# A change to a kernel

A Trainium2 kernel in Tile. Each change is traced through the code before it is run; then its result is given, and at the end why.

## The inputs

From the reference program:

~~~python
D_MODEL = 1024
BATCH = 1
SEQ = 512
DEPTH = 2
N_MEM = 256
XA_HEADS = 4
XA_HD = D_MODEL // XA_HEADS
W_A = D_MODEL
H_A = 8
HD_A = W_A // H_A
CONV_A = 4
C_RG = 8.0
W_B = D_MODEL // 2
POOL_WINDOWS = (2, 4, 8, 16)
G_B = len(POOL_WINDOWS)
HD_B = W_B // G_B
IN_AB = 2 * W_A + W_B
OUT_AB = W_A + W_B
CONV_C = 31
D_FF = 3 * D_MODEL
CONV_F = 3
EPS = 1e-6
N_EVEN = (DEPTH + 1) // 2
N_ODD = DEPTH // 2
kernel_name = "hybrid_rglru_pool_conformer_xattn_convffn"
~~~

The reference program's inputs, by name, type and shape:

~~~text
x: float32 [1, 512, 1024]
mem: float32 [1, 256, 1024]
ab_norm: float32 [1, 1024]
ab_w_in: float32 [1, 1024, 2560]
a_conv_w: float32 [1, 4, 1024]
a_conv_b: float32 [1, 1024]
a_gate_x_w: float32 [1, 8, 128, 128]
a_gate_x_b: float32 [1, 1024]
a_gate_a_w: float32 [1, 8, 128, 128]
a_gate_a_b: float32 [1, 1024]
a_lambda: float32 [1, 1024]
b_group_w: float32 [1, 4, 128, 128]
b_group_b: float32 [1, 512]
b_scale: float32 [1, 512]
ab_w_out: float32 [1, 1536, 1024]
c_norm: float32 [1, 1024]
c_w_pw1: float32 [1, 1024, 2048]
c_b_pw1: float32 [1, 2048]
c_dw_w: float32 [1, 31, 1024]
c_dw_b: float32 [1, 1024]
c_ln_g: float32 [1, 1024]
c_ln_b: float32 [1, 1024]
c_w_pw2: float32 [1, 1024, 1024]
c_b_pw2: float32 [1, 1024]
xa_norm: float32 [2, 1024]
xa_mem_norm: float32 [2, 1024]
xa_wq: float32 [2, 1024, 1024]
xa_wk: float32 [2, 1024, 1024]
xa_wv: float32 [2, 1024, 1024]
xa_wo: float32 [2, 1024, 1024]
f_norm: float32 [2, 1024]
f_w_up: float32 [2, 1024, 6144]
f_dw_w: float32 [2, 3, 3072]
f_dw_b: float32 [2, 3072]
f_w_down: float32 [2, 3072, 1024]
final_norm: float32 [1024]
~~~

## The kernel

This version passes the check below. Parts that the changes do not touch are left out, as marked.

~~~python
# ... lines 1 to 4 stand in the diff
from concourse import mybir
from concourse._compat import with_exitstack
from concourse.masks import make_identity
F32 = mybir.dt.float32
F32R = mybir.dt.float32r
AF = mybir.ActivationFunctionType
ALU = mybir.AluOpType
P = 128
T = 512
H = T // 2
D = 1024
C = D // P
M = 256
HEADS = 4
D_FF = 3 * D
CF = D_FF // P
# ... lines 21 to 29 stand in the diff
N_POOL = [4] * 7 + [0]
LAG = 5
KE = 4
ORDER = (0, 4, 1, 5, 2, 6, 3, 7)
B11, B21, B22, D1, N2, T3, T4 = range(7)
WINDOWS = (2, 4, 8, 16)
_PARAMS = [
    ("xa_mem_norm", 2 * C), ("ab_norm", C), ("a_conv_w", 4 * C), ("a_conv_b", C), ("a_gate_x_b", C), ("a_gate_a_b", C),
    ("a_lambda", C), ("b_group_b", 4), ("b_scale", 4), ("c_norm", C), ("c_b_pw1", 2 * C),
    ("c_dw_w", (TAPS - 4 * min(PE_GROUPS)) * C), ("c_dw_b", C), ("c_ln_g", C), ("c_ln_b", C), ("c_b_pw2", C),
    ("xa_norm", 2 * C), ("f_norm", 2 * C), ("f_dw_w", 6 * CF),
    ("f_dw_b", 2 * CF), ("final_norm", C), ("c_dw_pe", 32 * C),
]
_COL = {}
_n = 0
for _name, _w in _PARAMS:
# ... lines 46 to 75 stand in the diff
        uid[0] += 1
        return f"{s}_{uid[0]}"
    def act_r():
        return act.tile([P, T], F32R, tag="act", name=nm("act"))
    def act_f():
        return act.tile([P, T], F32, tag="act", name=nm("actf"))
    def big_f():
        return Room.pool.tile([P, 2 * T], F32, tag="big", name=nm("big"))
    def big_r():
        return Room.pool.tile([P, 2 * T], F32R, tag="big", name=nm("bigr"))
    def tmp_f(n=T):
        return tmp.tile([P, n], F32, tag="tmp", name=nm("tmp"))
    def main_ps():
        return psum.tile([P, T], F32, tag="mm", name=nm("mm"))
    def aux_ps():
        return aux.tile([P, T], F32, tag="aux", name=nm("aux"))
    wide = [True, 0]
    def mm_ps():
        wide[1] += 1
# ... lines 95 to 131 stand in the diff
            hi = wp.tile([P, D], F32R, tag="whi", name=nm("whi"))
            lo = wp.tile([P, D], F32R, tag="wlo", name=nm("wlo"))
            n = D // parts
            for i in range(0, D, n):
                split(raw[:, i : i + n], hi[:, i : i + n], lo[:, i : i + n], eng)
        return hi, lo
    def split(src, hi=None, lo=None, eng=None):
        hi = act_r() if hi is None else hi
        lo = act_r() if lo is None else lo
        A.activation(hi, src, AF.Copy)
        (eng or V).tensor_tensor(lo, src, hi.bitcast(F32), op=ALU.subtract)
# ... lines 143 to 151 stand in the diff
            hi, lo, i = hi[i // T], lo[i // T], i % T
        return hi[:, i : i + n], lo[:, i : i + n]
    class Norm:
        due = None
        def __init__(self, gain):
            self.gain, self.x, self.ss, self.n = gain, [None] * C, None, 0
        def feed(self, c):
            g = col(self.gain[0], self.gain[1] + c)
            hi, lo = act_r(), act_r()
            A.activation(hi, X[c], AF.Copy, scale=g)
            self.last = V.scalar_tensor_tensor(lo, X[c], g, hi.bitcast(F32), op0=ALU.mult, op1=ALU.subtract)
            self.x[c] = (hi, lo)
            sq = tmp_f()
            A.activation(sq, X[c], AF.Square)
            if self.ss is None:
# ... lines 167 to 174 left out
    class Forms:
        def __init__(self, gain):
            self.gain, self.x, self.ss, self.n, self.raw = gain, [None] * 4, None, 0, [None] * C
        def feed(self, c):
# ... lines 179 to 182 left out
            hi, lo = self.x[j]
# ... lines 184 to 211 left out
        def form(self, f, j):
            hi, lo = self.x[j]
            return hi[:, f], lo[:, f]
    class Scaled:
        def __init__(self, gain):
            self.gain, self.x, self.ss = gain, [None] * C, None
# ... lines 218 to 223 left out
        def scale(self):
            self.r = spread_scale(self.ss, onesf)
        def split(self, c):
            f = act_f()
            V.scalar_tensor_tensor(f, X[c], col(self.gain[0], self.gain[1] + c), self.r, op0=ALU.mult, op1=ALU.mult)
            self.x[c] = split(f)
    def mean_all(s, n=T):
        hi, lo = split(s, act_r()[:, :n], act_r()[:, :n])
        ps = stat_ps()
        PE.matmul(ps[:, :n], ones, hi, start=True, stop=False)
        PE.matmul(ps[:, :n], ones, lo, start=False, stop=True)
        return ps
    def rstd(s, n=T, keep=False):
        return scale_of(mean_all(s, n), n, keep)
    def quarters(ps, xs):
# ... lines 239 to 246 stand in the diff
        A.activation(f, ps, AF.Copy)
        PE.matmul(out, fourth, f, start=True, stop=True)
        return out
    def scale_of(ps, n=T, keep=False):
        sd = tmp_f(n)
        A.activation(sd, ps[:, :n], AF.Sqrt, bias=eps)
        r = small.tile([P, n], F32, tag="rs" if keep else "r", name=nm("r"), bufs=1 if keep else 2)
        V.reciprocal(r, sd)
        return r
    def spread_scale(s, weight):
        ps = stat_ps()
        for j in range(4):
            PE.matmul(ps[:, j : j + 1], s[:, j * P : (j + 1) * P], weight[:, :1], start=True, stop=True)
        rt = small.tile([P, 4], F32, tag="rtok", name=nm("rtok"), bufs=2)
        A.activation(rt, ps[:, :4], AF.Sqrt, bias=eps)
        V.reciprocal(rt, rt)
# ... lines 263 to 268 left out
        PE.matmul(out, unit, d, start=True, stop=True)
        return out
    def project(w, i, xs):
        ps = mm_ps()
        for k in range(C):
            mm3(ps, blk(w, k * P), xs[k], k == 0, k == C - 1)
        if Norm.due:
            Norm.due.r = rstd(Norm.due.ss)
            Norm.due = None
        return ps
    def project_all(ws, xs):
        ps = [mm_ps() for _ in ws]
        for k in range(C):
            for w, p in zip(ws, ps):
                mm3(p, blk(w, k * P), xs[k], k == 0, k == C - 1)
        return ps
    class Memory:
        r = rt = None
        def __init__(self, layer, eng=None, load=True):
            self.layer, self.eng = layer, eng
            self.m = [big_f(), big_f()]
# ... lines 290 to 296 stand in the diff
                at = slice(j * M, (j + 1) * M)
                g = col("xa_mem_norm", self.layer * C + h * 4 + j)
                A.activation(hi[:, at], self.m[h][:, at], AF.Copy, scale=g)
                V.scalar_tensor_tensor(
                    lo[:, at], self.m[h][:, at], g, hi[:, at].bitcast(F32), op0=ALU.mult, op1=ALU.subtract
                )
            self.xs[h] = hi, lo
        def outputs(self):
            self.k = [(big_r(), big_r()) for _ in range(2)]
            self.v = [(big_r(), big_r()) for _ in range(2)]
        def stats(self):
            sq = [self.m[0], self.m[1]]
            for h in range(2):
                A.activation(sq[h], self.m[h], AF.Square)
            s = sq[0]
            V.tensor_tensor(s, s, sq[1], op=ALU.add)
# ... lines 313 to 321 left out
        def chunk(self, c, at=0, n=M):
# ... lines 323 to 335 left out
        def values(self, nh, ready=()):
            ps = [mm_ps(), mm_ps()]
            for kp in range(4):
                w = ready[kp] if kp < len(ready) else self.piece(nh * 4 + kp)
                for i in range(2):
                    k = 2 * kp + i
                    for kc in range(2):
                        mm3(ps[kc], self.chunk(k, kc * P, P), blk(w, i * T, T), k == 0, k == C - 1)
            if Memory.rt is None:
                self.stats()
            for kc in range(2):
                hi, lo = blk(self.v[kc], nh * T, T)
                r = Memory.rt[:, kc : kc + 1]
                A.activation(hi, ps[kc], AF.Copy, scale=r)
                V.scalar_tensor_tensor(lo, ps[kc], r, hi.bitcast(F32), op0=ALU.mult, op1=ALU.subtract)
    def attention(layer, norm, mem, nxt):
        q, o, es, ps, acc = [None] * C, [None] * C, {}, {}, {}
# ... lines 353 to 357 left out
        def scores(h):
            es[h] = []
            for half in range(2):
# ... lines 361 to 374 left out
                for j in range(2):
                    A.activation(
                        e[:, j * M : (j + 1) * M], ps[:, j * M : (j + 1) * M], AF.Exp,
                        bias=mx[:, j : j + 1], scale=1.0 / 16.0, accum_out=sm[:, j : j + 1],
# ... lines 379 to 434 left out
        for n in range(3):
            back(n, range(6, C))
        for n in range(3, C):
# ... lines 438 to 459 stand in the diff
                load(p[:, 1], gate[:, T:])
                load(p[:, 0], value[:, T:])
                load(s1, value[:, :T])
                load(a11, gate[:, :T])
                load(a12, gate[:, T:])
                load(a22, value[:, T:])
                G.dma_start(s3, value[:, :T], accum_op=ALU.add)
# ... lines 467 to 473 stand in the diff
        def up(c):
            w = weights(c)
            x, wps, yps = aux_ps()[:, :H], main_ps()[:, :H], main_ps()[:, :H]
            def product(ps, a, f, first, last):
# ... lines 478 to 484 stand in the diff
            product(x, "a11", B11, True, False)
            copy(s1, x)
            product(wps, "s1", D1, True, False)
# ... lines 488 to 497 left out
            g = tmp.tile([P, T + 4], F32, tag="h", name=nm("h"), bufs=3)[:, 2:]
            G.memset(g[:, :2], 0.0)
            V.tensor_tensor(g[:, 2 + H :], wps, s2, op=ALU.add)
            V.tensor_tensor(g[:, 2 : 2 + H], yps, s1, op=ALU.add)
            V.tensor_tensor(g[:, 2:], g[:, 2:], norm.r, op=ALU.mult)
            y = tmp_f()
            dw = lambda j: col("f_dw_w", (layer * 3 + j) * CF + c)
            A.activation(y, g[:, 2:], AF.Identity, scale=dw(2), bias=col("f_dw_b", layer * CF + c))
            for j in (1, 0):
                V.scalar_tensor_tensor(y, g[:, j : j + T], dw(j), y, op0=ALU.mult, op1=ALU.add)
            A.activation(y, y, AF.Gelu_apprx_tanh)
            G.tensor_tensor(y, y, norm.r, op=ALU.mult)
            G.tensor_tensor(s5, s5, s3, op=ALU.subtract)
            V.scalar_tensor_tensor(y[:, :H], x, -1.0, y[:, :H], op0=ALU.mult, op1=ALU.mult)
# ... lines 512 to 527 stand in the diff
                    for k in range(GC):
                        mm3(ps, blk(w, k * 2 * P + i * P), ys[g * GC + k], k == 0, k == GC - 1)
                    V.tensor_tensor(X[n], X[n], ps, op=ALU.add)
                    if g == NG - 1:
                        nxt.feed(n)
        for g in range(NG):
# ... lines 534 to 538 left out
        if nxt:
            mem = Memory(1)
            mem.operand(0)
            mem.operand(1)
            mem.outputs()
# ... lines 544 to 548 left out
    def finish(y):
        w = [load_w(I["wdown"][(2 * NG - 1) * (C // 2) + j]) for j in range(C // 2)]
        for t, n_t in ((0, 2 * P), (2 * P, 2 * P)):
            blocks = n_t // P
            ss, st, gained = None, stat_ps(), []
            for n in range(C):
# ... lines 555 to 567 left out
                gained.append(g)
            for j in range(blocks):
                for s, first in ((ss, True), (sq, False)):
                    PE.matmul(st[:, j : j + 1], s[:, j * P : (j + 1) * P], onesf[:, :1], start=first, stop=not first)
            r = small.tile([P, 4], F32, tag="rtok", name=nm("rtok"), bufs=2)
            A.activation(r[:, :blocks], st[:, :blocks], AF.Sqrt, bias=eps)
            V.reciprocal(r[:, :blocks], r[:, :blocks])
            for j in range(blocks):
                o = big_f()
                for h in range(2):
                    ps = mm_ps() if j else aux_ps()
                    for c in range(4):
                        PE.transpose(ps[:, c * P : (c + 1) * P], gained[4 * h + c][:, j * P : (j + 1) * P], ident)
                    half = o[:, h * T : (h + 1) * T]
                    if h:
# ... lines 583 to 589 stand in the diff
        def load_in(kind, c):
            at = {"gate": 0, "rec": C, "pool": 2 * C}[kind]
            return load_w(I["win"][at + c])
        def rec(c, xr):
            ps = project(load_in("rec", c), c, norm.x)
            A.activation(xr, ps, AF.Identity, scale=col("a_conv_w", 3 * C + c), bias=col("a_conv_b", c))
            for s in (1, 2, 3):
                V.scalar_tensor_tensor(
                    xr[:, s:], ps[:, : T - s], col("a_conv_w", (3 - s) * C + c), xr[:, s:], op0=ALU.mult, op1=ALU.add
                )
            return split(xr)
        def gates(b, xr, xs):
            if b % 2 == 0:
                gw[b // 2] = load_w(I["wgates"][b // 2])
# ... lines 604 to 611 left out
            for i in range(2):
                at, c = slice(i * T, (i + 1) * T), 2 * b + i
# ... lines 614 to 616 left out
            for i in range(2):
                at = slice(i * T, (i + 1) * T)
# ... lines 619 to 623 left out
            for i in range(2):
                at = slice(i * T, (i + 1) * T)
# ... lines 626 to 635 left out
        def pool(g):
# ... lines 637 to 641 left out
            s, step = z, 1
            while step < w:
                new = tmp_f(T + 16)
                at = 2 * step - 1
                G.tensor_tensor(new[:, at:], s[:, at:], s[:, at - step : T + 16 - step], op=ALU.add)
                s, step = new, 2 * step
# ... lines 648 to 665 left out
        def sm8():
            return small.tile([P, C], F32, tag="sm8", name=nm("sm8"))
        nl, e, s, s2, acc = sm8(), sm8(), sm8(), sm8(), sm8()
        V.tensor_scalar(nl, lam, -1.0, None, op0=ALU.mult)
        V.tensor_tensor(e, lam, nl, op=ALU.max)
        A.activation(e, e, AF.Exp, scale=-1.0)
        V.tensor_scalar(s, e, 2.0, None, op0=ALU.add)
        V.reciprocal(s, s)
        V.tensor_tensor(s, s, e, op=ALU.mult)
        V.tensor_tensor(s2, s, s, op=ALU.mult)
# ... lines 676 to 678 left out
        V.scalar_tensor_tensor(acc, acc, 1.0, s, op0=ALU.add, op1=ALU.mult)
        V.tensor_scalar(nl, nl, 0.0, None, op0=ALU.max)
        lc = small.tile([P, C], F32, tag="lc", name="lc", bufs=1)
        V.scalar_tensor_tensor(lc, acc, 2.0, nl, op0=ALU.mult, op1=ALU.add)
# ... lines 683 to 686 left out
        at = _COL["a_gate_x_b"]
# ... lines 688 to 731 left out
        wide[0] = False
    def conformer(norm, nxt, mem, parked):
        fold = small.tile([P, 32], F32, tag="fold", name="fold", bufs=1)
        V.tensor_reduce(fold, ident.rearrange("p (a b) -> p a b", b=4), axis=mybir.AxisListType.X, op=ALU.add)
        hs, outs = [None] * C, []
        def gate(c, psb):
            b = tmp_f()
            A.activation(b, psb, AF.Sigmoid, bias=col("c_b_pw1", C + c))
            return b
        def pieces(c):
            return load_w(I["pw1"][C + c], V if c == 2 else G), load_w(I["pw1"][c], G)
        def glu(c, w):
            b = gate(c, project(w[0], c, norm.x))
            gated(c, b, project(w[1], c, norm.x))
        def gated(c, b, psa):
            h = tmp.tile([P, T + 4], F32, tag="h", name=nm("h"), bufs=3)
            G.memset(h[:, :4], 0.0)
# ... lines 749 to 758 stand in the diff
        def spread(c):
            n = 4 * PE_GROUPS[c]
            taps[c] = big_f()[:, : n * 32].rearrange("p (a b) -> p a b", b=32)
            first = _COL["c_dw_pe"] + c * 32
            w = par[:, first : first + n]
            G.tensor_tensor(
                taps[c], fold.unsqueeze(1).broadcast_to([P, n, 32]), w.unsqueeze(2).broadcast_to([P, n, 32]), op=ALU.mult
            )
        def conv_pe(c):
            accs[c] = aux_ps()
            def tile(g, j):
                s = 4 * g
                return PE.matmul(
# ... lines 772 to 782 stand in the diff
            first = 4 * PE_GROUPS[c]
            for s in range(first, first + N_POOL[c]):
                if s == first:
                    G.memset(z[:, :s], 0.0)
                    A.activation(z[:, s:], h[:, : T - s], AF.Copy, scale=tap(s, c))
                else:
                    f = tmp_f()
                    A.activation(f[:, s:], h[:, : T - s], AF.Copy, scale=tap(s, c))
                    G.tensor_tensor(z[:, s:], z[:, s:], f[:, s:], op=ALU.add)
            for i, s in enumerate(range(first + N_POOL[c], TAPS)):
                V.scalar_tensor_tensor(ps[:, s:], h[:, : T - s], tap(s, c), ps[:, s:], op0=ALU.mult, op1=ALU.add)
                if i == LAG and pend:
                    merge(*pend.pop())
            if pend:
                merge(*pend.pop())
            pend.append((c, z, ps))
        def merge(c, z, ps):
            if N_POOL[c]:
                V.scalar_tensor_tensor(z, ps, col("c_dw_b", c), z, op0=ALU.add, op1=ALU.add)
            else:
                A.activation(z, ps, AF.Identity, bias=col("c_dw_b", c))
            outs.append(z)
            if c % 4 == 3:
                quarters(mu, outs)
        pend, taps = [], [None] * C
        accs = [None] * C
        w = [load_w(I["pw1"][n]) for n in (C, 0, C + 1, 1)]
# ... lines 810 to 820 stand in the diff
        gated(0, gate(0, ps[0]), ps[1])
        gated(1, gate(1, ps[2]), project(w[3], 1, norm.x))
        mu = stat_ps()
        w = pieces(2)
        for c in range(C):
# ... lines 826 to 831 left out
            elif 1 < c < C - 1:
                glu(c + 1, w)
                if c < C - 2:
                    w = pieces(c + 2)
# ... lines 836 to 842 stand in the diff
                mem.eng = G
# ... lines 844 to 850 stand in the diff
                V.tensor_tensor(outs[c], outs[c], mean, op=ALU.subtract)
                sqs.append(tmp_f())
                A.activation(sqs[c], outs[c], AF.Square)
                if c % 4 == 3:
                    quarters(var, sqs)
            f = tmp_f()
            A.activation(f, var, AF.Copy)
            r = spread_scale(f, fourth)
            xs = []
            for c in range(C):
                V.tensor_tensor(outs[c], outs[c], r, op=ALU.mult)
# ... lines 862 to 868 stand in the diff
            for n in range(KE + 1, C):
                mem.keys(n)
        wide[0] = True
        def finish(n, ps):
            V.scalar_tensor_tensor(X[n], ps, col("c_b_pw2", n), X[n], op0=ALU.add, op1=ALU.add)
            nxt.feed(n)
        w = [load_w(I["pw2"][n]) for n in range(3)]
        for n, ps in enumerate(project_all(w, xs)):
            finish(n, ps)
        for n in range(3, C):
            finish(n, project(load_w(I["pw2"][n], G), n, xs))
        wide[0] = False
# ... lines 881 to 894 stand in the diff
    ready.append(load_w(raw=raw[1]))
    mem.outputs()
    mem.values(0, ready)
    for c in range(C):
        n0.feed(c)
    mem.values(1)
    n0.scale()
    for n in range(C):
        mem.keys(n)
# ... lines 904 to 906 left out
    mixer(n0, n1)
    attention(0, n1, mem, n2)
    mem, parked = ffn(0, n2, n3)
# ... lines 910 to 915 stand in the diff
def _pairs(w, rows):
    k, n = w.shape
    g = k // (rows * P)
    return w.reshape(g, rows, P, n // (2 * P), 2 * P).transpose(0, 3, 2, 1, 4).reshape(g, n // (2 * P), P, rows * 2 * P)
def _layout(inputs):
    a = {k: np.asarray(v) for k, v in inputs.items()}
    params = []
    w = np.concatenate([np.zeros((1, D), np.float32), a["c_dw_w"][0]])[::-1].reshape(8, 4, C, 4, 32)[:, ::-1]
    a["c_dw_w"] = a["c_dw_w"][:, : TAPS - 4 * min(PE_GROUPS)]
    a["c_dw_pe"] = w.transpose(2, 0, 3, 4, 1)
    for name, width in _PARAMS:
        params.append(a[name].reshape(width, P).T)
    wout = a["ab_w_out"][0]
    wout = np.concatenate([wout[: D // 2], wout[D:], wout[D // 2 : D]], axis=0)
    wv = a["xa_wv"].reshape(2, 4, 2, P, 2, T).transpose(0, 4, 1, 3, 2, 5).reshape(2 * C, P, D)
# ... lines 931 to 953 left out
def kernel(**inputs):
# ... lines 955 to 957 left out
    arrays, args = {}, {}
    for name, a in _layout(inputs).items():
        a = np.ascontiguousarray(a)
        arrays[f"in_{name}"] = a
        args[name] = nc.dram_tensor(f"in_{name}", a.shape, mybir.dt.from_np(a.dtype), kind="ExternalInput").ap()
# ... lines 963 to 967 left out
~~~

## The check

Each version is built for the chip and then run in the instruction-level simulator with its race detector on. The run must end, and the outputs must be finite and agree with the reference within bounds. A version can fail by a data race, a semaphore race, a deadlock, NaN or inf, wrong values, a read of memory that it has not written, or a refusal by the build. The simulator fills memory that was never written with NaN and refuses most reads of bytes that still belong to an earlier tile. Tile gives a tile its slot at its first write; tiles of one tag take their slots in the order in which the code first writes them, while other ready work may be reordered; a deadlock over slots is found when the kernel is built.

## Change 1, to the kernel above

~~~diff
--- before.py
+++ after.py
@@ -1,4 +1,6 @@
-from contextlib import ExitStack
+import bisect
+import heapq
+from contextlib import ExitStack, contextmanager
 import numpy as np
 import concourse.bass as bass
 import concourse.tile as tile
@@ -21,9 +23,9 @@
 NG = 6
 GC = CF // NG
 EPS = 1e-6
-AHEAD = 100
-AHEAD_LOAD = 250
-URGENT = 600
+FIFO_TAGS = ("mm", "aux", "stat", "raw", "whi", "wlo", "h")
+DUE_TAGS = ("act",)
+PE_WINDOW = 60
 C_RG = 8.0
 TAPS = 31
 PE_GROUPS = [3] * 7 + [8]
@@ -46,30 +48,401 @@
     _COL[_name] = _n
     _n += _w
 NPAR = _n
+_REGIONS = {}
+class Tiled:
+    def __init__(self, pool, shape, dtype, tag, name, psum, real=None):
+        self.pool, self.shape, self.dtype, self.tag, self.name, self.psum = pool, list(shape), dtype, tag, name, psum
+        self.actual = real
+        self.reads, self.writes, self.nodes = [], [], []
+    def real(self):
+        if self.actual is None:
+            self.actual = self.pool.make(self)
+        return self.actual
+class View:
+    def __init__(self, tile, steps=()):
+        self.tile, self.steps = tile, steps
+    def _step(self, *step):
+        return View(self.tile, self.steps + (step,))
+    def __getitem__(self, at):
+        return self._step("at", at if isinstance(at, tuple) else (at,))
+    def rearrange(self, pattern, **sizes):
+        return self._step("rearrange", pattern, tuple(sorted(sizes.items())))
+    def unsqueeze(self, axis):
+        return self._step("unsqueeze", axis)
+    def broadcast_to(self, shape):
+        return self._step("broadcast_to", tuple(shape))
+    def bitcast(self, dtype):
+        return self._step("bitcast", dtype)
+    def window(self, n):
+        return self._step("window", n)
+    def real(self):
+        ap = self.tile.real()
+        for kind, *a in self.steps:
+            if kind == "at":
+                ap = ap[a[0]]
+            elif kind == "rearrange":
+                ap = ap.rearrange(a[0], **dict(a[1]))
+            elif kind == "window":
+                ap = ap.unsqueeze(1).broadcast_to([ap.shape[0], a[0], ap.shape[1]])
+                dims = [list(d) for d in ap.ap]
+                dims[1][0] = 1
+                ap = bass.AP(ap.tensor, ap.offset, dims)
+            elif kind == "broadcast_to":
+                ap = ap.broadcast_to(list(a[0]))
+            else:
+                ap = getattr(ap, kind)(*a)
+        return ap
+    def region(self):
+        key = (tuple(self.tile.shape), repr(self.steps))
+        if key not in _REGIONS:
+            rows = self.tile.shape[0]
+            rest = self.tile.shape[1:]
+            cols = np.broadcast_to(np.arange(int(np.prod(rest))).reshape(rest), [rows] + list(rest))
+            part = np.broadcast_to(np.arange(rows).reshape([rows] + [1] * len(rest)), cols.shape)
+            extra = 0
+            for kind, *a in self.steps:
+                if kind == "at":
+                    cols, part = cols[a[0]], part[a[0]]
+                elif kind == "rearrange":
+                    sizes = dict(a[1])
+                    if a[0] == "p (a b) -> p a b":
+                        n = cols.shape[1]
+                        s = (sizes["a"], n // sizes["a"]) if "a" in sizes else (n // sizes["b"], sizes["b"])
+                        cols, part = (x.reshape((x.shape[0],) + s) for x in (cols, part))
+                    else:
+                        assert a[0] == "p a b -> p (a b)", a[0]
+                        cols, part = (x.reshape(x.shape[0], -1) for x in (cols, part))
+                elif kind == "unsqueeze":
+                    cols, part = np.expand_dims(cols, a[0]), np.expand_dims(part, a[0])
+                elif kind == "broadcast_to":
+                    cols, part = np.broadcast_to(cols, a[0]), np.broadcast_to(part, a[0])
+                elif kind == "window":
+                    extra = a[0] - 1
+            flags = np.zeros(int(np.prod(rest)) + extra, bool)
+            row = cols[0].ravel()
+            for e in range(extra + 1):
+                flags[row + e] = True
+            mask = int.from_bytes(np.packbits(flags, bitorder="little").tobytes(), "little")
+            _REGIONS[key] = int(part.min()), int(part.max()), mask, cols.shape
+        return _REGIONS[key]
+    @property
+    def shape(self):
+        return list(self.region()[3])
+class Pool:
+    def __init__(self, rec, name, bufs, psum=False, open_pool=None, real=None):
+        self.rec, self.name, self.bufs, self.psum, self.actual, self.open_pool = rec, name, bufs, psum, real, open_pool
+        self.caps = {}
+    def tile(self, shape, dtype, tag, name, bufs=None):
+        self.caps.setdefault(tag, bufs or self.bufs)
+        return View(Tiled(self, shape, dtype, tag, name, self.psum))
+    def make(self, t):
+        if self.actual is None:
+            self.actual = self.open_pool()
+        return self.actual.tile(t.shape, t.dtype, tag=t.tag, name=t.name, bufs=self.caps[t.tag])
+class Node:
+    def __init__(self, index, eng):
+        self.index, self.eng, self.calls, self.us, self.tail = index, eng, [], 0.0, 0.0
+        self.table = None
+        self.before, self.after = set(), set()
+        self.start = self.end = None
+class Engine:
+    def __init__(self, rec, name, actual):
+        self.rec, self.name, self.actual = rec, name, actual
+    def __getattr__(self, method):
+        return lambda *args, **how: self.rec.call(self, method, args, how)
+class Recorder:
+    HOP = 0.15
+    WIRE = 0.85 / (256 * 1024)
+    LAND = 2.0
+    def __init__(self, tc):
+        self.tc, self.nc = tc, tc.nc
+        self.nodes, self.tiles, self.open = [], [], None
+        nc = tc.nc
+        self.V, self.A, self.G, self.PE, self.SP = (
+            Engine(self, n, a)
+            for n, a in (("DVE", nc.vector), ("ACT", nc.scalar), ("POOL", nc.gpsimd), ("PE", nc.tensor), ("SP", nc.sync))
+        )
+    @contextmanager
+    def atomic(self):
+        assert self.open is None
+        self.open = False
+        yield
+        self.open = None
+    def call(self, eng, method, args, how):
+        if self.open:
+            node = self.open
+            assert node.eng == eng.name
+        else:
+            node = Node(len(self.nodes), eng.name)
+            self.nodes.append(node)
+            if self.open is False:
+                self.open = node
+        writes = [args[0]] + ([how["accum_out"]] if "accum_out" in how else [])
+        reads = [a for a in list(args[1:]) + [v for k, v in how.items() if k != "accum_out"] if isinstance(a, View)]
+        for v in reads:
+            self.touch(node, v, False)
+        for v in writes:
+            if isinstance(v, View):
+                self.touch(node, v, True)
+        node.calls.append((eng.actual, method, args, how))
+        self.cost(node, eng.name, method, args, how, reads)
+        return node
+    def touch(self, node, v, write):
+        t = v.tile
+        lo, hi, mask, _ = v.region()
+        if t.psum:
+            lo, hi, mask = 0, 127, 1
+        if not t.nodes:
+            self.tiles.append(t)
+        if not t.nodes or t.nodes[-1] is not node:
+            t.nodes.append(node)
+        def meets(e):
+            return e[0] <= hi and lo <= e[1] and e[2] & mask
+        for e in t.writes + (t.reads if write else []):
+            if meets(e) and e[3] is not node:
+                node.before.add(e[3])
+        if write:
+            keep = lambda e: not (lo <= e[0] and e[1] <= hi and (e[2] & mask) == e[2])
+            t.writes = [e for e in t.writes if keep(e)]
+            t.reads = [e for e in t.reads if keep(e)]
+            t.writes.append((lo, hi, mask, node))
+        else:
+            t.reads.append((lo, hi, mask, node))
+    def cost(self, node, eng, method, args, how, reads):
+        out = args[0]
+        n = int(np.prod((reads[0] if not isinstance(out, View) else out).shape[1:]))
+        if method == "dma_start":
+            src = out if isinstance(out, View) else reads[0]
+            node.tail += self.WIRE * 4 * n * src.shape[0]
+            node.us += {"SP": 0.06, "ACT": 0.06, "POOL": 1.1}[eng]
+        elif eng == "PE":
+            if method == "transpose":
+                node.us += 0.115
+            elif out.shape[0] == 32:
+                node.us += 0.43 / 4
+            else:
+                plain = args[1].tile.dtype == F32
+                node.us += max(0.11, 0.0135 + n / 2400.0) * (4 if plain and n > 128 else 1)
+        elif eng == "ACT":
+            wide = max([n] + [int(np.prod(r.shape[1:])) for r in reads[:1]])
+            node.us += 0.2 + wide * 0.00083
+            if isinstance(how.get("scale"), View) or isinstance(how.get("bias"), View):
+                node.us += 0.08 + 0.08 * isinstance(how.get("bias"), View)
+            if "accum_out" in how:
+                node.us += 0.2
+            f = args[2]
+            if f not in (AF.Copy, AF.Identity, AF.Square):
+                node.table = f
+        elif eng == "DVE":
+            wide = max([n] + [int(np.prod(r.shape[1:])) for r in reads[:1]])
+            if method == "reciprocal":
+                node.us += 0.15 + wide * 0.00625
+            elif method == "tensor_tensor_scan":
+                node.us += 0.2 + wide * 0.0025
+            elif method in ("memset", "tensor_scalar"):
+                node.us += 0.07 + wide * 0.00105
+            else:
+                node.us += 0.18 + wide * 0.00107
+        else:
+            node.us += 0.08 + n * (0.00236 if method != "memset" else 0.001)
+    def plan(self):
+        nodes = self.nodes
+        for o in nodes:
+            for b in o.before:
+                b.after.add(o)
+        ideal = 0.0
+        for o in nodes:
+            o.ideal = None
+            if o.eng == "PE":
+                o.ideal = ideal
+                ideal += o.us
+        end = ideal
+        for t in self.tiles:
+            t.first = t.nodes[0]
+        for o in nodes:
+            o.makes = []
+        for t in self.tiles:
+            t.first.makes.append(t)
+        def late(extra):
+            for o in reversed(nodes):
+                due = end if o.ideal is None else o.ideal + o.us
+                for a in list(o.after) + extra.get(o, []):
+                    due = min(due, a.due - self.HOP - (o.tail + self.LAND if o.tail else 0.0))
+                o.due = due - 1.15 * o.us
+        def turn(t):
+            return (t.first.due if t.tag in DUE_TAGS else 0.0, t.first.index)
+        late({})
+        tags = {}
+        for t in self.tiles:
+            tags.setdefault((id(t.pool), t.tag), []).append(t)
+        extra = {}
+        for (_, tag), ts in tags.items():
+            ts.sort(key=lambda t: turn(t))
+            if tag in FIFO_TAGS:
+                cap = ts[0].pool.caps[tag]
+                for t, u in zip(ts, ts[cap:]):
+                    for o in t.nodes:
+                        if o.index < u.first.index:
+                            extra.setdefault(o, []).append(u.first)
+        late(extra)
+        queue = {}
+        for k, ts in tags.items():
+            ts.sort(key=lambda t: turn(t))
+            for i, t in enumerate(ts):
+                t.ticket, t.key = i, k
+            queue[k] = [list(range(len(ts))), ts[0].pool.caps[ts[0].tag]]
+        rooms = []
+        for t in self.tiles:
+            if t.pool.open_pool and t.pool not in rooms:
+                rooms.append(t.pool)
+        rooms.sort(key=lambda p: p.name)
+        left_in = {p: sum(1 for t in self.tiles if t.pool is p) for p in rooms}
+        wait = {o: len(o.before) for o in nodes}
+        users = {t: len(t.nodes) for t in self.tiles}
+        ready = {e: [] for e in ("PE", "ACT", "DVE", "POOL", "SP")}
+        free = dict.fromkeys(ready, 0.0)
+        events = [0.0]
+        soon = []
+        done = 0
+        wire, table, now = 0.0, None, 0.0
+        count = 0
+        def rank(o):
+            return o.index if o.eng == "PE" else o.due
+        for o in nodes:
+            if not wait[o]:
+                heapq.heappush(soon, (0.0, o.index, "ready", o))
+        finished = []
+        pe_next = [o for o in nodes if o.eng == "PE"]
+        head = 0
+        while done < len(nodes):
+            while soon and soon[0][0] <= now + 1e-9:
+                _, _, what, o = heapq.heappop(soon)
+                if what == "ready":
+                    bisect.insort(ready[o.eng], (rank(o), o.index, o))
+                elif what == "end":
+                    for t in set(o.touched):
+                        users[t] -= 1
+                        if not users[t]:
+                            queue[t.key][1] += 1
+                            if t.pool in left_in:
+                                left_in[t.pool] -= 1
+            for e, r in ready.items():
+                if free[e] > now + 1e-9:
+                    continue
+                while head < len(pe_next) and pe_next[head].start is not None:
+                    head += 1
+                for i, (_, _, o) in enumerate(r):
+                    if e == "PE" and head < len(pe_next) and o.index > pe_next[min(head + PE_WINDOW, len(pe_next) - 1)].index:
+                        break
+                    need = {}
+                    ok = True
+                    for t in o.makes:
+                        q = queue[t.key]
+                        need[t.key] = need.get(t.key, 0) + 1
+                        if q[1] < need[t.key] + bisect.bisect_left(q[0], t.ticket):
+                            ok = False
+                            break
+                        if t.pool in left_in and any(left_in[p] for p in rooms[: rooms.index(t.pool)]):
+                            ok = False
+                            break
+                    if not ok:
+                        continue
+                    us = o.us
+                    if o.table is not None and o.table != table:
+                        us += 1.28
+                        table = o.table
+                    o.start = now
+                    free[e] = now + us
+                    o.end = now + us
+                    if o.tail:
+                        wire = max(wire, o.end) + o.tail
+                        o.end = wire + self.LAND
+                    for t in o.makes:
+                        queue[t.key][0].remove(t.ticket)
+                        queue[t.key][1] -= 1
+                    del r[i]
+                    done += 1
+                    heapq.heappush(soon, (o.end, o.index, "end", o))
+                    for a in o.after:
+                        wait[a] -= 1
+                        a.at = max(getattr(a, "at", 0.0), o.end + (0.0 if a.eng == o.eng and not o.tail else self.HOP))
+                        if not wait[a]:
+                            heapq.heappush(soon, (a.at, a.index, "ready", a))
+                    break
+            later = [f for f in free.values() if f > now + 1e-9]
+            if soon:
+                later.append(max(soon[0][0], now + 1e-6))
+            if done < len(nodes):
+                if not later:
+                    raise RuntimeError(
+                        f"the plan stands still at {now:.1f} with {len(nodes) - done} left: "
+                        + "; ".join(
+                            f"{e} {[(o.calls[0][1], str(getattr(o.calls[0][2][0], 'tile', None) and o.calls[0][2][0].tile.name), [(t.tag, t.ticket, queue[t.key][0][:2], queue[t.key][1]) for t in o.makes]) for _, _, o in r[:3]]}"
+                            for e, r in ready.items() if r
+                        )
+                    )
+                now = min(later)
+        self.span = max(o.end for o in nodes)
+        return sorted(nodes, key=lambda o: (o.start, o.index))
+    def run(self):
+        for o in self.nodes:
+            o.touched = []
+        for t in self.tiles:
+            for o in t.nodes:
+                o.touched.append(t)
+        traced = self.nc.cur_bb.bb.instructions
+        last, taken = {}, {}
+        real = lambda a: a.real() if isinstance(a, View) else a
+        def follow(i, j):
+            self.tc.add_manual_dep(
+                i, j.name,
+                mybir.DependencyInfo(mybir.DependencyClass.NoSync, mybir.DependencyReason.DATA), reason="plan",
+            )
+        for o in self.plan():
+            n = len(traced)
+            for eng, method, args, how in o.calls:
+                getattr(eng, method)(*[real(a) for a in args], **{k: real(v) for k, v in how.items()})
+            for i in traced[n:]:
+                if i.engine in last:
+                    follow(i, last[i.engine])
+                last[i.engine] = i
+            for t in o.makes:
+                if t.key in taken and taken[t.key].engine != traced[n].engine:
+                    follow(traced[n], taken[t.key])
+                taken[t.key] = traced[n]
 @with_exitstack
 def trunk(ctx: ExitStack, tc: tile.TileContext, I: dict, out: bass.AP):
     nc = tc.nc
-    V, A, G, PE = nc.vector, nc.scalar, nc.gpsimd, nc.tensor
-    cpool = ctx.enter_context(tc.tile_pool(name="const", bufs=1))
-    xpool = ctx.enter_context(tc.tile_pool(name="x", bufs=1))
-    act = ctx.enter_context(tc.tile_pool(name="act", bufs=32))
-    wp = ctx.enter_context(tc.tile_pool(name="w", bufs=4))
-    tmp = ctx.enter_context(tc.tile_pool(name="tmp", bufs=8))
-    small = ctx.enter_context(tc.tile_pool(name="small", bufs=8))
-    psum = ctx.enter_context(tc.tile_pool(name="ps", bufs=5, space=bass.MemoryType.PSUM))
-    stat = ctx.enter_context(tc.tile_pool(name="stat", bufs=1, space=bass.MemoryType.PSUM))
-    aux = ctx.enter_context(tc.tile_pool(name="aux", bufs=2, space=bass.MemoryType.PSUM))
+    rec = Recorder(tc)
+    V, A, G, PE, SP = rec.V, rec.A, rec.G, rec.PE, rec.SP
+    cpool = Pool(rec, "const", 1, real=ctx.enter_context(tc.tile_pool(name="const", bufs=1)))
+    xpool = Pool(rec, "x", 1, real=ctx.enter_context(tc.tile_pool(name="x", bufs=1)))
+    act = Pool(rec, "act", 32, real=ctx.enter_context(tc.tile_pool(name="act", bufs=32)))
+    wp = Pool(rec, "w", 4, real=ctx.enter_context(tc.tile_pool(name="w", bufs=4)))
+    tmp = Pool(rec, "tmp", 8, real=ctx.enter_context(tc.tile_pool(name="tmp", bufs=8)))
+    small = Pool(rec, "small", 8, real=ctx.enter_context(tc.tile_pool(name="small", bufs=8)))
+    psum = Pool(
+        rec, "ps", 5, True, real=ctx.enter_context(tc.tile_pool(name="ps", bufs=5, space=bass.MemoryType.PSUM))
+    )
+    stat = Pool(
+        rec, "stat", 1, True, real=ctx.enter_context(tc.tile_pool(name="stat", bufs=1, space=bass.MemoryType.PSUM))
+    )
+    aux = Pool(
+        rec, "aux", 2, True, real=ctx.enter_context(tc.tile_pool(name="aux", bufs=2, space=bass.MemoryType.PSUM))
+    )
     class Room:
         stack = None
         pool = None
         count = 0
     def room(kind, bufs):
-        if Room.stack is not None:
-            Room.stack.close()
-        Room.stack = ExitStack()
         Room.count += 1
-        Room.pool = Room.stack.enter_context(tc.tile_pool(name=f"{kind}{Room.count}", bufs=bufs))
-    ctx.callback(lambda: Room.stack.close())
+        name = f"{kind}{Room.count}"
+        def open_pool():
+            if Room.stack is not None:
+                Room.stack.close()
+            Room.stack = ExitStack()
+            return Room.stack.enter_context(tc.tile_pool(name=name, bufs=bufs))
+        Room.pool = Pool(rec, f"{Room.count}{kind}", bufs, open_pool=open_pool)
     room("big", 15)
     uid = [0]
     def nm(s):
@@ -95,37 +468,38 @@
         return aux_ps() if wide[0] and wide[1] % 7 in (2, 5) else main_ps()
     def stat_ps():
         return stat.tile([P, T], F32, tag="stat", name=nm("stat"))
-    eps = cpool.tile([P, 1], F32, tag="eps", name="eps")
-    G.memset(eps, EPS)
+    def const(tag, shape, dtype, fill=None):
+        v = cpool.tile(shape, dtype, tag=tag, name=tag, bufs=1)
+        if fill is not None:
+            nc.gpsimd.memset(v.tile.real(), fill)
+        return v
+    eps = const("eps", [P, 1], F32, EPS)
     A.activation(small.tile([P, 1], F32, tag="warm", name="warm", bufs=1), eps, AF.Copy)
-    par = cpool.tile([P, NPAR], F32, tag="par", name="par")
+    par = const("par", [P, NPAR], F32)
     A.dma_start(par[:, : 3 * C], I["params"][:, : 3 * C])
     xall = xpool.tile([P, C, T], F32, tag="x", name="x")
     X = [xall[:, c] for c in range(C)]
     def col(name, i=0):
         j = _COL[name] + i
         return par[:, j : j + 1]
-    onesf = cpool.tile([P, P], F32, tag="onesf", name="onesf")
-    G.memset(onesf, 1.0 / D)
-    fourth = cpool.tile([P, P], F32, tag="fourth", name="fourth")
-    G.memset(fourth, 1.0 / 32)
-    unit = cpool.tile([P, P], F32, tag="unit", name="unit")
-    G.memset(unit, 1.0)
-    ones = cpool.tile([P, P], F32R, tag="ones", name="ones")
+    onesf = const("onesf", [P, P], F32, 1.0 / D)
+    fourth = const("fourth", [P, P], F32, 1.0 / 32)
+    unit = const("unit", [P, P], F32, 1.0)
+    ones = const("ones", [P, P], F32R)
     V.tensor_copy(ones, onesf)
     idle = stat_ps()
     for _ in range(14):
         PE.matmul(idle[:, :P], onesf, onesf, start=True, stop=True)
-    ident = cpool.tile([P, P], F32, tag="ident", name="ident")
-    make_identity(nc, ident)
-    invt = cpool.tile([P, 16], F32, tag="invt", name="invt")
+    ident = const("ident", [P, P], F32)
+    make_identity(nc, ident.tile.real())
+    invt = const("invt", [P, 16], F32)
     for t in range(16):
-        G.memset(invt[:, t : t + 1], 1.0 / (t + 1))
-    def load_w(src=None, eng=None, raw=None, parts=1, ahead=AHEAD, park=False):
-        with tc.high_priority(0 if raw is not None else ahead):
+        nc.gpsimd.memset(invt.tile.real()[:, t : t + 1], 1.0 / (t + 1))
+    def load_w(src=None, eng=None, raw=None, parts=1, park=False):
+        if True:
             if raw is None:
                 raw = wp.tile([P, D], F32, tag="raw", name=nm("raw"), bufs=3)
-                nc.sync.dma_start(raw, src)
+                SP.dma_start(raw, src)
             if park:
                 both = [split(raw[:, i : i + T], None, None, eng) for i in (0, T)]
                 return [b[0] for b in both], [b[1] for b in both]
@@ -143,9 +517,10 @@
         return hi, lo
     def mm3(ps, w, x, first, last, chain=False):
         (wh, wl), (xh, xl) = w, x
-        PE.matmul(ps, wh, xh, start=first, stop=False, skip_group_check=chain)
-        PE.matmul(ps, wh, xl, start=False, stop=False, skip_group_check=chain)
-        PE.matmul(ps, wl, xh, start=False, stop=last, skip_group_check=chain)
+        with rec.atomic():
+            PE.matmul(ps, wh, xh, start=first, stop=False, skip_group_check=chain)
+            PE.matmul(ps, wh, xl, start=False, stop=False, skip_group_check=chain)
+            PE.matmul(ps, wl, xh, start=False, stop=last, skip_group_check=chain)
     def blk(w, i, n=P):
         hi, lo = w
         if isinstance(hi, list):
@@ -239,8 +614,8 @@
         def quarter(j):
             n = len(xs) - 4 + j
             return PE.matmul(ps[32 * j : 32 * j + 32], onesf[:, :32], xs[n], start=n < 4, stop=n >= 4)
-        with tc.issue_after(quarter(3).ins):
-            for j in range(3):
+        with rec.atomic():
+            for j in range(4):
                 quarter(j)
     def total(ps, out):
         f = tmp_f()
@@ -290,7 +665,7 @@
             self.xs = [None, None]
             if load:
                 for h in range(2):
-                    nc.sync.dma_start(self.m[h], I["mem"][h])
+                    SP.dma_start(self.m[h], I["mem"][h])
         def operand(self, h):
             hi, lo = big_r(), big_r()
             for j in range(4):
@@ -438,22 +813,17 @@
             back(n, range(C))
     def ffn(layer, norm, nxt):
         ys = {}
-        chain, spare = [], []
+        spare = []
         def half(src):
             if not spare:
                 hi = wp.tile([P, D], F32R, tag="whi", name=nm("whi"))
                 lo = wp.tile([P, D], F32R, tag="wlo", name=nm("wlo"))
                 spare.extend([(hi[:, T:], lo[:, T:]), (hi[:, :T], lo[:, :T])])
             return split(src, *spare.pop())
-        def load(out, src):
-            if chain:
-                with tc.issue_after(chain.pop().ins):
-                    chain.append(nc.sync.dma_start(out, src))
-            else:
-                chain.append(nc.sync.dma_start(out, src))
+        load = SP.dma_start
         def weights(c):
             gate, value = (I["wup"][(layer * 2 + i) * CF + c] for i in range(2))
-            with tc.high_priority(AHEAD_LOAD):
+            if True:
                 p = wp.tile([P, 2, T], F32, tag="raw", name=nm("raw"), bufs=3)
                 s3, s1, a11, a12, a22 = [act_f() for _ in range(5)]
                 load(s3, gate[:, :T])
@@ -467,7 +837,7 @@
                 G.dma_start(p[:, 1], value[:, T:], accum_op=ALU.add)
                 G.dma_start(s1, value[:, T:], accum_op=ALU.add)
                 G.dma_start(p, s3.unsqueeze(1).broadcast_to([P, 2, T]), accum_op=ALU.add)
-            with tc.high_priority(AHEAD):
+            if True:
                 s2, s4 = p[:, 0], p[:, 1]
                 return dict((n, half(b)) for n, b in zip(
                     ("a11", "s1", "s2", "s4", "s3", "a12", "a22"), (a11, s1, s2, s4, s3, a12, a22)))
@@ -478,7 +848,7 @@
                 for j in range(4):
                     mm3(ps, blk(w[a], j * P), norm.form(f, j), first and j == 0, last and j == 3, True)
             def copy(out, ps, scale=1.0):
-                with tc.high_priority(URGENT):
+                if True:
                     A.activation(out, ps, AF.Copy, scale=scale)
             s, t = tmp_f(), tmp_f()
             s1, s2, s3, s5 = s[:, :H], s[:, H:], t[:, :H], t[:, H:]
@@ -512,16 +882,16 @@
             V.tensor_tensor(y[:, H:], s5, y[:, H:], op=ALU.mult)
             ys[c] = split(y)
         def down_weights(g, j):
-            with tc.high_priority(AHEAD_LOAD):
+            if True:
                 halves = [act_f(), act_f()]
                 for i in range(2):
                     load(halves[i], I["wdown"][(layer * NG + g) * (C // 2) + j][:, i * T : (i + 1) * T])
-            with tc.high_priority(AHEAD):
+            if True:
                 w = [half(h) for h in halves]
                 return [h for h, l in w], [l for h, l in w]
         def down(g, js=range(C // 2)):
             for j in js:
-                w = load_w(I["wdown"][(layer * NG + g) * (C // 2) + j]) if g == NG - 1 else down_weights(g, j)
+                w = down_weights(g, j)
                 for i in range(2):
                     n = 2 * j + i
                     ps = mm_ps()
@@ -583,7 +953,7 @@
                         A.activation(half, ps, AF.Copy, scale=r[:, j : j + 1])
                     else:
                         V.tensor_scalar(half, ps, r[:, j : j + 1], None, op0=ALU.mult)
-                    (A if h else nc.sync).dma_start(out[t // P + j][:, h * T : (h + 1) * T], half)
+                    (A if h else SP).dma_start(out[t // P + j][:, h * T : (h + 1) * T], half)
     def mixer(norm, nxt):
         gw = {}
         h_of, y = [None] * C, [None] * (C + 4)
@@ -749,10 +1119,7 @@
             V.scalar_tensor_tensor(h[:, 4:], psa, col("c_b_pw1", c), b, op0=ALU.add, op1=ALU.mult)
             stacked = [act_f() for _ in range(4)]
             for j in range(4):
-                v = h[32 * j : 32 * j + 32, 1 : 1 + T].unsqueeze(1).broadcast_to([32, 4, T])
-                dims = [list(d) for d in v.ap]
-                dims[1][0] = 1
-                nc.sync.dma_start(stacked[j], bass.AP(v.tensor, v.offset, dims))
+                SP.dma_start(stacked[j], h[32 * j : 32 * j + 32, 1 : 1 + T].window(4))
             hs[c] = h[:, 4:], stacked
         def tap(s, c):
             return col("c_dw_w", (TAPS - 1 - s) * C + c)
@@ -772,11 +1139,10 @@
                     accs[c][32 * j : 32 * j + 32, s:], taps[c][:, 4 * g + j], hs[c][1][j][:, : T - s],
                     start=s == 0, stop=g == PE_GROUPS[c] - 1,
                 )
-            with tc.issue_after(tile(0, 3).ins):
-                for g in range(PE_GROUPS[c]):
-                    for j in range(3 if g == 0 else 4):
-                        last = tile(g, j)
-            return last
+            for g in range(PE_GROUPS[c]):
+                with rec.atomic():
+                    for j in range(4):
+                        tile(g, j)
         def conv(c):
             h, ps = hs[c][0], accs[c]
             z = act_f()
@@ -810,11 +1176,11 @@
         for n in range(KE):
             mem.keys(n, parked[n])
             if n == 1:
-                with tc.high_priority(URGENT):
+                if True:
                     norm.scale()
         spread(0)
         spread(1)
-        with tc.high_priority(URGENT):
+        if True:
             for c in range(C):
                 norm.split(c)
         ps = project_all(w[:3], norm.x)
@@ -836,7 +1202,7 @@
             gate2 = b
             if c == C - 1:
                 mem.keys(KE)
-            last = conv_pe(c)
+            conv_pe(c)
             if c < C - 2:
                 spread(c + 2)
             elif c == C - 1:
@@ -844,7 +1210,7 @@
                 ready = [mem.piece(i, park=True) for i in range(4)] + [mem.piece(i) for i in range(4, 8)]
             conv(c)
         merge(*pend.pop())
-        with tc.high_priority(URGENT):
+        if True:
             mean = total(mu, aux_ps())
             var, sqs = aux_ps(), []
             for c in range(C):
@@ -862,7 +1228,7 @@
                 f = act_f()
                 A.activation(f, outs[c], AF.Silu, scale=col("c_ln_g", c), bias=col("c_ln_b", c))
                 xs.append(split(f))
-        with tc.issue_after(last.ins):
+        if True:
             mem.values(0, ready[:4])
             mem.values(1, ready[4:])
             mem.eng = None
@@ -881,14 +1247,14 @@
     n0 = Scaled(("ab_norm", 0))
     mem = Memory(0, load=False)
     raw = [wp.tile([P, D], F32, tag="raw", name=nm("raw"), bufs=3) for _ in range(2)]
-    nc.sync.dma_start(mem.m[0][:, :T], I["mem"][0][:, :T])
-    nc.sync.dma_start(raw[0], I["wv"][0])
-    nc.sync.dma_start(mem.m[0][:, T:], I["mem"][0][:, T:])
-    nc.sync.dma_start(mem.m[1], I["mem"][1])
-    nc.sync.dma_start(raw[1], I["wv"][1])
-    nc.sync.dma_start(par[:, 3 * C :], I["params"][:, 3 * C :])
+    SP.dma_start(mem.m[0][:, :T], I["mem"][0][:, :T])
+    SP.dma_start(raw[0], I["wv"][0])
+    SP.dma_start(mem.m[0][:, T:], I["mem"][0][:, T:])
+    SP.dma_start(mem.m[1], I["mem"][1])
+    SP.dma_start(raw[1], I["wv"][1])
+    SP.dma_start(par[:, 3 * C :], I["params"][:, 3 * C :])
     for c in range(C):
-        nc.sync.dma_start(X[c], I["x"][c])
+        SP.dma_start(X[c], I["x"][c])
     mem.operand(0)
     ready = [load_w(raw=raw[0])]
     mem.operand(1)
@@ -910,6 +1276,8 @@
     conformer(n3, n4, mem, parked)
     attention(1, n4, mem, n5)
     ffn(1, n5, None)
+    rec.run()
+    Room.stack.close()
 def _cols(w):
     k, n = w.shape
     return w.reshape(k // P, P, n // P, P).transpose(2, 1, 0, 3).reshape(n // P, P, k)
~~~

### Trace

1. Hunks in order.
- Imports; `AHEAD`, `AHEAD_LOAD`, `URGENT` give way to `FIFO_TAGS`, `DUE_TAGS`, `PE_WINDOW`.
- New `Tiled`, `View`, `Pool`, `Node`, `Engine`, `Recorder`: calls are recorded, list-scheduled in `plan`, emitted in `run` with NoSync edges.
- Pools are wrapped with the same `bufs`; `room` opens its pool lazily.
- `const`: memsets of eps, onesf, fourth, unit, invt and `make_identity` go straight to `nc`.
- `load_w` and the DMA hunks: priorities dropped, `SP.dma_start` recorded.
- `mm3`: three matmuls form one node.
- `quarters`: j = 0..3 in one node, one PSUM tile.
- ffn `load`: the `issue_after` chain is gone.
- `down`: always `down_weights` (tag act, then whi/wlo).
- `gated`: `window(4)` source on h.
- `conv_pe`: four tiles per node.
- `issue_after(last.ins)` removed; `rec.run()` and `Room.stack.close()` at the end.

2. The central fact: `run` emits in `plan` order, so Tile derives its dependencies from the new order. Any pair that `touch` fails to link can be swapped, and Tile would then synchronise the swapped order. Every missing edge is a possible wrong value or unwritten read.

3. `touch` edges. A read takes edges from overlapping `t.writes`; a write from overlapping writes and reads. A covering write drops old entries, but it already depends on them, so the order holds transitively. In-place calls such as `V.tensor_tensor(X[n], X[n], ps)` register the read first, then the write. For PSUM, `lo, hi, mask = 0, 127, 1` makes the tile one region: writers are chained in recorded order, and two readers stay unordered in the plan. Tile serialises two engines on one bank itself.

4. Accumulating DMAs. `G.dma_start(s3, value[:, :T], accum_op=ALU.add)` is recorded only as a write. Does it still follow `load(s3, gate[:, :T])`? The loop over `t.writes` runs for writes too, so it does. `G.dma_start(p, s3...broadcast_to)` reads s3 and writes columns 0..1023 of p, which meets both `p[:, 0]` (0..511) and `p[:, 1]` (512..1023) writers. The removed chain only ordered issue on SP; it carried no data wait.

5. Masks. `row = cols[0].ravel()` takes the columns of the first partition. `X[c]` gives c·512..c·512+511, disjoint per c. `window(4)` on `h[32j:32j+32, 1:513]`: `extra = 3`, flags cover 1..515 in an array of 516+3. That meets the memset `h[:, :4]` and the write `h[:, 4:]`. `real()` rebuilds the same AP as the removed lines, last column 1+3+511 = 515 of 516. In `up`, `g[:, j:j+T]` for j = 0 is tile columns 2..513 and meets the memset at 2..3. `bitcast` between F32R and F32 keeps the element size. The `_REGIONS` key holds shape and steps, which fix the region.

6. Views that could escape `reads`. Positional and keyword views are all collected, `bias`, `scale` and `accum_out` included. Output DMAs have a DRAM `args[0]` and an SBUF read; their targets `out[t // P + j][:, h*T:...]` are disjoint. `rearrange` asserts on any pattern but two; `fold` and `spread` use `"p (a b) -> p a b"`. Other patterns, or `View` attributes in lines 167–223 and 353–434, are left out.

7. Constants. The memsets are traced before any recorded call, so Tile sees the write first. `Pool.make` reads `self.caps[t.tag]`, set in `tile`. `ones` and `par` are written by recorded calls: `par[:, :24]` on ACT and `par[:, 24:]` on SP, each linked to its `col` readers by mask.

8. Emission order. Does sorting by `(o.start, o.index)` respect edges? A successor becomes ready at `o.end` plus a hop, and `us > 0`, so its start is later. Every `follow` edge points backwards in the emitted list, so these edges form no cycle. `mm3` merges three calls into one node that no other node interleaves; all its predecessors have lower index.

9. `quarters` and `conv_pe`. The old order was j = 3, 0, 1, 2; the new is 0, 1, 2, 3. Each output `ps[32j:32j+32]` is its own quadrant. The Trainium skill, "PSUM — Partial Sum Buffer", states that a first matmul clears bits only on the quadrants it writes and that different column tiles may share a bank. So `start=n < 4` for n = 0..3 and accumulation for n = 4..7 are independent per quadrant. In `conv_pe`, g = 0 has s = 0 and writes all 512 columns; g = 2 (or 7 for c = 7) stops. All operands span 128 rows, so no two row tiles meet. Whether the group check prefers quadrant 3 first is not in the printed lines.

10. Slots in the plan. A tile with ticket k starts only if free slots reach `need` plus the count of earlier unstarted tickets. For index-ordered tags this reserves room for program order. For act, tickets follow `due`; along an edge the predecessor's due is strictly smaller, so tickets agree with data edges. Can a reserved early ticket wait on a slot of another tag whose holder needs a later act ticket? With 32 act slots nearly full this is possible, and it raises "the plan stands still". `down` adds two act halves for g = 5, as g = 0..4 already take. The count cannot be formed from the printed lines.

11. Slots in Tile. A slot is freed in the plan only when all `users` have ended, which is before the new tile's first write in emitted order. First writes per tag are chained through `taken`, or by `last` on one engine. The plan is therefore a feasible execution of the emitted program. Constant tags have cap 1 and one tile each. `idle`, written 14 times, releases stat after its last node.

12. Rooms. `rooms.sort` on `"1big"`, `"2…"` orders correctly below ten rooms; the later `room` calls are left out. A tile of room r is made only when `left_in` is 0 for all earlier rooms, so `open_pool` closes the old stack after every instruction on its tiles is emitted. `ffn(0)` creates `Memory(1)` tiles that `conformer` and `attention(1)` use, while `conformer` makes new `big_f` tiles; both must be in one room. Pools close in stack order: `Room.stack.close()` precedes the exit of `ctx`.

13. Builder interface. `traced = self.nc.cur_bb.bb.instructions` is captured once; `traced[n]` needs it to be live and to grow. `add_manual_dep(i, j.name, ...)` passes the later instruction first. A reversed meaning would give cycles, and a copied list would give an index error. The Trainium skill does not say which holds. The form matches `issue_after`, which adds an edge from the later instruction to the earlier one.

14. Weighing. No printed line shows a missing edge, an illegal operand or a bad index; arithmetic is unchanged and only its order moves. The open risks are all at build time: a stall in `plan` over act tickets (step 10), an unsupported `View` use in unseen lines (step 6), the builder interface (step 13). None is shown to occur. The riskiest new access is the `window(4)` DMA from h, closed by `flags[row + e] = True`, which ties it to both writers of h. The forecast is a pass, with a build refusal or slot deadlock as the main alternatives.

Verdict before the run: it passes the check (chance of passing: 62 in 100).

### Result

The version deadlocked.

~~~text
DeadlockException: Deadlock detected!
Tile raw_701_167 (needed by I-168, InstDMACopy from kernel.py::404) is waiting for a slot of tag 'raw' of pool 'w' (bufs=3); all of that tag's slots are held by raw_629_160, raw_657_162, raw_678_165.
If the tiles on a line above must be live at the same time, raise bufs= for their tag or give some of them another tag.
  line 1332, in kernel: with tile.TileContext(nc) as tc:
~~~

## Trying a fix

All three slots of `raw` (bufs=3) are held by raw_629_160, raw_657_162 and raw_678_165 when the DMA I-168 asks for raw_701_167. The name spacing, 21 then 23, fits successive `p` tiles of `weights(c)`. `touch` adds edges only where regions meet, so `load(p[:, 0], ...)` has none to `load(p[:, 1], ...)`. `plan` takes a slot and checks tickets only for `makes`, attached to the first recorded node, `t.nodes[0]`. The other load has no predecessor and starts early, out of FIFO order, without a slot. `run` then emits it as the real first write. Change 1's `touch` and `makes` set this off. Every toucher must follow the slot-taking node. An edge in `touch` also covers halves of `whi`/`wlo`, `big` tiles behind the room test, and `z`'s memset and activation.

~~~diff
--- before.py
+++ after.py
@@ -195,4 +195,6 @@
         if not t.nodes:
             self.tiles.append(t)
+        if t.nodes and t.nodes[0] is not node:
+            node.before.add(t.nodes[0])
         if not t.nodes or t.nodes[-1] is not node:
             t.nodes.append(node)
~~~

Each tile's first emitted write now belongs to the node that passed the ticket, free-slot and room tests, so the emitted order fits the slot counts. New edges point from lower to higher index and make no cycle. The main risk is in `plan`: slots once taken without a count are now waited for, and `act` tickets by due may stand still against `tmp` or `big`, which have no extra edges. Missing edges in left-out lines weigh less. Chance of passing: 66 in 100.

The patched version passed the check.

The run confirms the edge in `touch`, on no chip; the stall feared for `act` tickets did not appear. The patch cures the fault but adds more order than needed: in the plan each later toucher waits for the end of `t.nodes[0]`, where its start suffices, so loads of other `X[c]` wait for `X[0]` to land. "Each tile's first emitted write" is false of constants such as `eps`, written outside the plan. The `p` spacing was a guess, resting on left-out lines 488 to 497, and the try leaves out the gap of 28 between raw_629 and raw_657, which does not fit 21 or 23.

## Why change 1 failed

The deciding rule comes from the stated check: Tile gives a tile its slot at its first write in emitted order. Once the unordered half of `p` is emitted first, its slot is not free again until the tile's other load and readers have run, and `follow(i, last[i.engine])` queues that other load behind the SP loads emitted before it. One of these, I-168, waits for a slot of `raw`, so no slot can come free.

In the original kernel the calls were traced in program order, so the raw tiles were first written, and took their slots, in the order of the code.

On a chip. The build stops while the instructions are being ordered, so no program exists and nothing reaches a chip.

The trace in hindsight. Step 11 went wrong: "First writes per tag are chained through `taken`" and "The plan is therefore a feasible execution". It assumed that `t.first` is also the first write emitted. Its claim that a slot is freed "before the new tile's first write in emitted order" is false for the same reason.

Step 4 set the columns of `p[:, 0]` and `p[:, 1]` apart but never asked what orders their two loads. Its remark that the removed chain "only ordered issue on SP" is true, but it did not ask what orders those loads once the chain and program order are both gone.

Step 10 ("starts only if free slots reach `need`") and step 12 ("made only when `left_in` is 0") are false for the same reason: both tests run only over `o.makes`. Step 8's "no cycle" holds for `follow` edges alone, not together with slot waits. Step 14's "No printed line shows a missing edge" is false: the printed `touch` leaves `load(p[:, 0], ...)` with no edge to `t.first`, and its list of open risks omits this one.

The stall over act tickets in step 10 and the interface doubt in step 13 did not stop the patched version.

To carry over. When a change reorders instructions under its own slot accounting, list every tile written in disjoint parts and check that the node charged with the slot is forced ahead of the tile's other writers. A DMA load with no predecessor can otherwise become the first write and take a slot out of turn.
